# A change to a kernel

A Trainium2 kernel in raw Bass. Each change is traced through the code before it is run; then its result is given, and at the end why.

## The inputs

From the reference program:

~~~python
D_MODEL = 1024
BATCH = 1
SEQ = 512
DEPTH = 2
GRID_W = 64
CTX_LEN = 256
N_EVEN = (DEPTH + 1) // 2
N_ODD = DEPTH // 2
EPS = 1e-6
ROPE_BASE = 10000.0
RET_HEADS = 4
RET_DK = 128
RET_DV = 128
RET_CHUNK = 128
RET_QK = RET_HEADS * RET_DK
RET_VW = RET_HEADS * RET_DV
LRU_WIDTH = 512
LRU_BLOCKS = 8
LRU_BLOCK = LRU_WIDTH // LRU_BLOCKS
LRU_CONV = 4
LRU_C = 8.0
AB_SPLITS = (RET_QK, 2 * RET_QK, 2 * RET_QK + RET_VW, 2 * RET_QK + 2 * RET_VW,
             2 * RET_QK + 2 * RET_VW + LRU_WIDTH)
AB_IN = 2 * RET_QK + 2 * RET_VW + 2 * LRU_WIDTH
AB_MIX = RET_VW + LRU_WIDTH
MLA_HEADS = 16
MLA_NOPE = 64
MLA_ROPE = 32
MLA_V = 64
MLA_Q_RANK = 384
MLA_KV_RANK = 256
MLA_IN = MLA_Q_RANK + MLA_KV_RANK + MLA_ROPE
MLA_Q_BLOCK = 128
MLA_SCALE = (MLA_NOPE + MLA_ROPE) ** -0.5
MOE_GROUPS = 4
MOE_PER_GROUP = 8
MOE_EXPERTS = MOE_GROUPS * MOE_PER_GROUP
MOE_TOPK = 2
MOE_HIDDEN = 512
MOE_BLOCK = 128
kernel_name = 'hybrid_retention_rglru_mla_hmoe_dit'
~~~

The reference program's inputs, by name, type and shape:

~~~text
x: float32 [1, 512, 1024]
c: float32 [1, 1024]
ctx: float32 [1, 256, 1024]
c_ctx: float32 [1024]
ada_w: float32 [2, 1024, 6144]
ada_b: float32 [2, 6144]
norm_g: float32 [2, 2, 1024]
ab_w_in: float32 [1, 1024, 3072]
ab_w_out: float32 [1, 1024, 1024]
ret_decay_logit: float32 [1, 2, 4]
lru_conv_w: float32 [1, 4, 512]
lru_conv_b: float32 [1, 512]
lru_gate_w: float32 [1, 2, 2, 8, 64, 64]
lru_gate_b: float32 [1, 2, 2, 512]
lru_lambda: float32 [1, 2, 512]
mla_w_in: float32 [1, 1024, 672]
mla_q_norm_g: float32 [1, 384]
mla_kv_norm_g: float32 [1, 256]
mla_w_uq: float32 [1, 384, 1536]
mla_w_ukv: float32 [1, 256, 2048]
mla_w_out: float32 [1, 1024, 1024]
moe_group_w: float32 [2, 1024, 4]
moe_group_b: float32 [2, 4]
moe_expert_w: float32 [2, 1024, 32]
moe_expert_b: float32 [2, 32]
moe_w_gate: float32 [2, 32, 1024, 512]
moe_w_up: float32 [2, 32, 1024, 512]
moe_w_down: float32 [2, 32, 512, 1024]
final_norm_g: float32 [1024]
~~~

## The kernel

This version passes the check below. Parts that the changes do not touch are left out, as marked.

~~~python
import math
from contextlib import ExitStack
import numpy as np
import concourse.bass as bass
from concourse import mybir
F32 = mybir.dt.float32
I32 = mybir.dt.int32
ALU = mybir.AluOpType
ACT = mybir.ActivationFunctionType
AX = mybir.AxisListType.X
P = 128
DM = 1024
# ... lines 13 to 16 left out
KD = DM // P
# ... lines 18 to 22 left out
RH, RD = 4, 128
# ... lines 24 to 33 left out
E = G * EPG
HID = 512
HT_N = HID // P
# ... lines 37 to 39 left out
class Chain:
    def __init__(self, eng, sem, base=0):
        self.eng, self.sem, self.n = eng, sem, base
    def __call__(self, ins):
        self.n += 1
        ins.then_inc(self.sem, 1)
        self.eng.wait_ge(self.sem, self.n)
# ... lines 47 to 74 left out
def constants(nc, c):
    with Scope(nc, "const") as s:
# ... lines 77 to 79 left out
        def _(pool):
            nc.gpsimd.memset(c.ident[:], 0.0).then_inc(zeroed, 1)
            nc.gpsimd.memset(c.ones[:], 1.0).then_inc(zeroed, 1)
            pool.wait_ge(zeroed, 2)
            nc.gpsimd.affine_select(out=c.ident[:], in_=c.ident[:], compare_op=ALU.not_equal, fill=1.0,
# ... lines 85 to 88 left out
def adaln(nc, c, a, k):
# ... lines 90 to 95 left out
    with Scope(nc, "ada") as s:
# ... lines 97 to 107 left out
        norm = NormModulate(nc, c, a, s, 0, 0, 0, lambda eng, t: eng.wait_ge(c.x_ready, 16 * NT), pairs=2)
        block = s.block()
        def store_mods(eng, l, r0, r1, sem):
            for st in range(2):
                eng.dma_start(c.mods[st, l].rearrange("(r j n) -> j r n", j=4, n=512)[:, r0:r1],
# ... lines 113 to 137 left out
        def _(act):
# ... lines 139 to 150 left out
            nc.scalar.activation(sT[:, :, 0:2], craw[:].rearrange("p s k -> p k s"), ACT.Silu).then_inc(silu_done, 1)
# ... lines 152 to 232 left out
class NormModulate(RowNorm):
    def __init__(self, nc, c, a, s, layer, sub, t0, x_ready, h_out=None, sb=None, hT_free=None,
# ... lines 235 to 237 left out
        self.layer, self.sub, self.h_out, self.hT_free = layer, sub, h_out, hT_free
# ... lines 239 to 249 left out
        self.m_ready, self.m_done, self.scaled, self.h_done, self.tr_done, self.ev_act, self.ev_dve = (
# ... lines 251 to 255 left out
    def load_gains(self, sp):
        sp.dma_start(self.g[:], self.a["norm_g"][self.layer, self.sub:self.sub + 1, :]
                     .to_broadcast([P, DM])).then_inc(self.g_ready, 16)
    def load_shift_scale(self, sp):
        for st in self.streams:
            sp.dma_start(self.mb[:, st].rearrange("p r n -> p (r n)"),
                         self.c.mods[st, self.layer:self.layer + 1, self.sub * 3 * DM:(self.sub * 3 + 2) * DM]
                         .to_broadcast([P, 2 * DM])).then_inc(self.m_ready, 16)
    def load_router(self, sp):
        a, layer = self.a, self.layer
        sp.dma_start(self.rw[:, :, 0:G], a["moe_group_w"][layer].rearrange("(k p) n -> p k n", p=P)).then_inc(self.rw_ready, 16)
        sp.dma_start(self.rw[:, :, G:], a["moe_expert_w"][layer].rearrange("(k p) n -> p k n", p=P)).then_inc(self.rw_ready, 16)
        sp.dma_start(self.rb[:, 0:G], a["moe_group_b"][layer:layer + 1, :].to_broadcast([P, G])).then_inc(self.rw_ready, 16)
        sp.dma_start(self.rb[:, G:], a["moe_expert_b"][layer:layer + 1, :].to_broadcast([P, E])).then_inc(self.rw_ready, 16)
    def logits(self, pe, t):
# ... lines 271 to 274 left out
        for k in range(KD):
            last = self.nc.tensor.matmul(self.lps[:, t, :], self.c.hT[:, k, t * P:(t + 1) * P], self.rw[:, k, :],
# ... lines 277 to 283 left out
    def store(self, sp):
        if self.h_out is None:
            return
        for t in range(self.T):
            sp.wait_ge(self.h_done, t + 1)
# ... lines 289 to 312 left out
    def shift(self, pool, t):
# ... lines 314 to 316 left out
        self.nc.gpsimd.tensor_add(h, h, self.mb[:, st, 0, :]).then_inc(self.h_done, 1)
    def bank(self, t, half):
        return self.tp[2 * (t % self.pairs) + half]
    def transpose(self, pe, t):
        pe.wait_ge(self.h_done, t + 1)
        for half in range(2):
            if t >= self.pairs:
                pe.wait_ge(self.ev_dve if half else self.ev_act, t - self.pairs + 1)
            for j in range(4):
                k = 4 * half + j
                last = self.nc.tensor.transpose(self.bank(t, half)[:, j, :], self.h[:, t % self.HB, k * P:(k + 1) * P],
                                                self.c.ident[:])
            last.then_inc(self.tr_done, 1)
    def first_half(self, act, t):
# ... lines 331 to 333 left out
        self.nc.scalar.copy(self.c.hT[:, 0:4, t * P:(t + 1) * P], self.bank(t, 0)[:]).then_inc(self.ev_act, 1)
    def second_half(self, eng, t, copy=None):
        if t == 0 and self.hT_free:
            self.hT_free(eng)
        eng.wait_ge(self.tr_done, 2 * t + 2)
        (copy or self.nc.vector.tensor_copy)(self.c.hT[:, 4:8, t * P:(t + 1) * P], self.bank(t, 1)[:]).then_inc(self.ev_dve, 1)
# ... lines 340 to 347 left out
U_CTX = PADL
U_LAT = PADL + CTX + PADR + PADL
U_LEN = U_LAT + SEQ + PADR
def ab_project(nc, c, a, k, hT, rows, u, yT):
    with Scope(nc, "abp") as s:
# ... lines 353 to 359 left out
        R, I = ([s.sb(f"{n}{i}", [P, TOK]) for i in range(2)] for n in "ri")
# ... lines 361 to 371 left out
        gps = [s.ps(f"gps{i}", [P, 512]) for i in range(4)]
# ... lines 373 to 384 left out
        C = len(channel_groups)
        UNITS = [(d, ct) for d in range(2) for ct in range(LT)]
        BEFORE = [3 + j * (len(groups) - C - 4) // len(UNITS) for j in range(len(UNITS))]
        def copied(i):
            if i < C:
                return (ev_dve, i // 2 + 1) if i % 2 else (ev_act, i // 2 + 1)
            return ev_act, C // 2 + i - C + 1
        def channels_out(copy, i):
            b, (ct, o, n) = groups[i]
            at = (U_LAT if o else U_CTX) if b == 4 else o
            return copy((u if b == 4 else yT)[:, ct, at:at + n], ps[i % RB][:, 0:n])
        @block.sync
        def _(sp):
            def block_of(n):
                b = BLOCKS_IN_ORDER[n]
                sp.dma_start(w[n % S][:], a["ab_w_in"][0, :, b * 512:(b + 1) * 512]
                             .rearrange("(k p) n -> p k n", p=P)).then_inc(w_ready[n % S], 16)
            block_of(0)
            for t in range(CONV):
                sp.dma_start(cw[:, t, :], a["lru_conv_w"][0, t].rearrange("(c p) -> p c", p=P),
                             allow_slow_non_contiguous=True).then_inc(p_ready, 16)
            sp.dma_start(cw[:, CONV, :], a["lru_conv_b"][0].rearrange("(c p) -> p c", p=P),
                         allow_slow_non_contiguous=True).then_inc(p_ready, 16)
            block_of(1)
            sp.dma_start(cs[:], a["ret_cs"]).then_inc(cs_ready, 16)
            for dg in range(4):
                sp.dma_start(gb[:, dg, :], a["lru_gate_b"][0, dg // 2, dg % 2].rearrange("(c p) -> p c", p=P),
                             allow_slow_non_contiguous=True).then_inc(p_ready, 16)
            sp.wait_ge(gw_zero, 1)
            for dg in range(4):
                for half in range(2):
                    src = a["lru_gate_w"][0, dg // 2, dg % 2].rearrange("(c b) i j -> b i c j", b=2)
                    sp.dma_start(gw[half * LB:(half + 1) * LB, dg, :, half * LB:(half + 1) * LB],
                                 src[half]).then_inc(gw_ready, 16)
            for n in range(2, 6):
                sp.wait_ge(w_free, n - S + 1)
# ... lines 421 to 427 stand in the diff
        @block.gpsimd
        def _(pool):
            link = Chain(pool, pchain)
            nc.gpsimd.memset(u[:], 0.0).then_inc(cleared, 1)
            nc.gpsimd.memset(gw[:], 0.0).then_inc(gw_zero, 1)
            nc.gpsimd.memset(zero[:], 0.0).then_inc(z_set, 1)
            pool.wait_ge(y_ready, 1)
            for ct in range(LT):
                y = yT[:, ct, :]
                link(nc.gpsimd.tensor_tensor(gt[:], y, y, ALU.mult))
                link(nc.gpsimd.tensor_scalar(gt[:], gt[:], 0.044715, 1.0, ALU.mult, ALU.add))
                nc.gpsimd.tensor_tensor(gt[:], gt[:], y, ALU.mult).then_inc(y_in, 1)
                pool.wait_ge(y_out, ct + 1)
                link(nc.gpsimd.tensor_scalar(gt[:], gt[:], 0.5, 0.5, ALU.mult, ALU.add))
                nc.gpsimd.tensor_tensor(y, y, gt[:], ALU.mult).then_inc(gelu_done, 1)
                pool.wait_ge(gelu_done, ct + 1)
            pool.wait_ge(cs_ready, 16)
            for n, (b, lo) in enumerate((b, lo) for b in range(2) for lo in (0, L2)):
                pool.wait_ge(*copied(C + (b + 1) * NT - 1))
                x = rows[:, b, CT + lo:CT + lo + L2, :].rearrange("p t (h two n) -> p t h two n", h=RH, two=2)
                x1, x2 = x[:, :, :, 0, :], x[:, :, :, 1, :]
                co, si = (cs[:, i, lo:lo + L2, None, :].to_broadcast([P, L2, RH, RD // 2]) for i in range(2))
                link(nc.gpsimd.tensor_tensor(t1[:], x1, si, ALU.mult))
                link(nc.gpsimd.tensor_tensor(t2, x2, si, ALU.mult))
                link(nc.gpsimd.tensor_tensor(x1, x1, co, ALU.mult))
                link(nc.gpsimd.tensor_tensor(x2, x2, co, ALU.mult))
                link(nc.gpsimd.tensor_tensor(x1, x1, t2, ALU.subtract))
                nc.gpsimd.tensor_tensor(x2, x2, t1[:], ALU.add).then_inc(rotated, 1)
                pool.wait_ge(rotated, n + 1)
        @block.tensor
        def _(pe):
            for i, (b, what) in enumerate(groups):
                n = BLOCKS_IN_ORDER.index(b)
                if i == 0 or groups[i - 1][0] != b:
                    pe.wait_ge(w_ready[n % S], 16 * (n // S + 1))
                if i >= RB:
                    pe.wait_ge(*copied(i - RB))
                for kk in range(KD):
                    if i >= C:
                        last = nc.tensor.matmul(ps[i % RB][:], hT[:, kk, what * P:(what + 1) * P], w[n % S][:, kk, :],
                                                start=(kk == 0), stop=(kk == KD - 1))
                    else:
                        ct, o, m = what
                        last = nc.tensor.matmul(ps[i % RB][:, 0:m], w[n % S][:, kk, ct * P:(ct + 1) * P],
                                                hT[:, kk, o:o + m], start=(kk == 0), stop=(kk == KD - 1))
# ... lines 473 to 476 left out
                if i - C + 1 in BEFORE:
# ... lines 478 to 483 left out
                    for g in range(2):
                        for e, (o, m) in enumerate(PARTS):
                            last = nc.tensor.matmul(gps[2 * g + e][:, 0:m], gw[:, 2 * d + g, ct, :], x[:, ct, o:o + m],
# ... lines 487 to 489 left out
        def _(act):
            act.wait_ge(cleared, 1)
            for i in range(0, C, 2):
                act.wait_ge(mm, i + 1)
                channels_out(nc.scalar.copy, i).then_inc(ev_act, 1)
            act.wait_ge(p_ready, 16 * (CONV + 5))
            act.wait_ge(n4_done, 1)
            def row_groups(lo, hi):
                for i in range(C + lo, C + hi):
# ... lines 499 to 502 left out
                    else:
                        nc.scalar.copy(rows[:, b, t, :], ps[i % RB][:]).then_inc(ev_act, 1)
            for j, (d, ct) in enumerate(UNITS):
# ... lines 506 to 509 left out
                for g in range(2):
                    for e, (o, m) in enumerate(PARTS):
                        nc.scalar.activation((R, I)[g][j % 2][:, o:o + m], gps[2 * g + e][:, 0:m], ACT.Sigmoid,
# ... lines 513 to 644 left out
def retention(nc, c, a, k, rows, qT, kT, w, w_ready, gate, gate_ready, ms):
    ORDER = (list(range(NT)), list(range(CT))[::-1] + list(range(CT, NT))[::-1])
    with Scope(nc, "ret") as s:
# ... lines 648 to 652 left out
        up = [s.ps(f"up{d}", [P, RH, RD]) for d in range(2)]
# ... lines 654 to 679 left out
        def _(pe):
            def transposes(t):
                for x, ps, ev, tr in ((q_t, tq, evq, trq), (k_t, tk, evk, trk)):
                    if t >= 1:
                        pe.wait_ge(ev, t)
                    for h in range(RH):
                        last = nc.tensor.transpose(ps[:, h, :], x[:, t, h * RD:(h + 1) * RD], c.ident[:])
# ... lines 687 to 689 left out
            for n in range(NT - 1):
                for d in range(2):
# ... lines 692 to 695 left out
                    for h in range(RH):
                        last = nc.tensor.matmul(up[d][:, h, :], k_t[:, t, h * RD:(h + 1) * RD], vz[d][:, h, :],
# ... lines 698 to 724 left out
        def _(act):
            for t in range(NT):
                act.wait_ge(trq, t + 1)
                nc.scalar.copy(qT[:, :, t * P:(t + 1) * P], tq[:]).then_inc(evq, 1)
                act.wait_ge(trk, t + 1)
                nc.scalar.copy(kT[:, :, t * P:(t + 1) * P], tk[:]).then_inc(evk, 1)
            nc.scalar.activation(rows[:, 3], rows[:, 3], ACT.Silu).then_inc(tail, 1)
            for t in range(NT):
                act.wait_ge(o_done, t + 1)
                nc.scalar.copy(rows[:, 0, t, :].rearrange("p (h e) -> p h e", h=RH), op[t % 2][:]).then_inc(o_ev, 1)
        @block.vector
        def _(dve):
# ... lines 737 to 742 left out
            for n in range(NT - 1):
                for d in range(2):
                    t, nxt = ORDER[d][n], ORDER[d][n + 1]
                    dve.wait_ge(u_done, 2 * n + d + 1)
                    if n == 0:
                        V.tensor_copy(st[:, d, nxt], up[d][:]).then_inc(st_done, 1)
                    else:
# ... lines 750 to 752 left out
                        V.tensor_tensor(st[:, d, nxt], st[:, d, nxt], up[d][:], ALU.add).then_inc(st_done, 1)
# ... lines 754 to 765 left out
def ab_output(nc, c, a, gate, rows, yT, w, w_ready, ms):
    with Scope(nc, "abo") as s:
        rT = rows[:, 2].rearrange("p t n -> p (t n)").rearrange("p (h n) -> p h n", h=RH)
        sg = rows[:, 3]
# ... lines 770 to 776 left out
        norm = NormModulate(nc, c, a, s, 0, 1, 0, lambda eng, t: eng.wait_ge(x_done, 2 * t + 2), c.h_rows,
# ... lines 778 to 786 left out
        def _(act):
            act.wait_ge(norm.eps_set, 1)
            nc.scalar.activation(root[:], ms[:], ACT.Sqrt, scale=1.0 / RD, bias=norm.eps[:]).then_inc(root_done, 1)
            for t in range(NT):
                act.wait_ge(tr, t + 1)
                nc.scalar.copy(rT[:, :, t * P:(t + 1) * P], tp[t % 2][:]).then_inc(tr_ev, 1)
# ... lines 793 to 798 left out
        def _(dve):
# ... lines 800 to 804 left out
            for t in range(NT):
# ... lines 806 to 808 left out
                V.tensor_tensor(ret[:, t], ret[:, t], sg[:, t], ALU.mult).then_inc(r_done, 1)
# ... lines 810 to 824 left out
        def _(pe):
            for t in range(NT):
# ... lines 827 to 829 left out
                for h in range(RH):
                    last = nc.tensor.transpose(tp[t % 2][:, h, :], ret[:, t, h * RD:(h + 1) * RD], c.ident[:])
# ... lines 832 to 861 left out
def load_gates(sp, c, gate, ready, layer, sub, streams):
    for st in range(streams):
        sp.dma_start(gate[:, st], c.mods[st, layer:layer + 1, (sub * 3 + 2) * DM:(sub * 3 + 3) * DM]
                     .to_broadcast([P, DM])).then_inc(ready, 16)
def ab_layer(nc, c, a, k):
    with Scope(nc, "ab") as s:
        rows = s.sb("rows", [P, 4, NT, QK])
        yT = s.sb("yT", [P, LT, TOK])
        with Scope(nc, "abh") as s2:
            u = s2.sb("u", [P, LT, U_LEN])
            ab_project(nc, c, a, k, c.hT, rows, u, yT)
# ... lines 873 to 877 left out
        qT, kT = c.hT[:, 0:RH, :], c.hT[:, RH:2 * RH, :]
        retention(nc, c, a, k, rows, qT, kT, w, w_ready, gate, gate_ready, ms)
        ab_output(nc, c, a, gate, rows, yT, w, w_ready, ms)
def mla_latents(nc, c, a, hT, k):
    IN = QR + KVR + ROPE
    L = NT - CT
    with Scope(nc, "mlat") as s:
# ... lines 885 to 911 left out
        def _(pe):
            pe.wait_ge(k.w_in_ready, 16)
            for t in range(NT):
                if t >= 2:
                    pe.wait_ge(ev, t - 1)
                for k_ in range(KD):
                    if t >= CT:
                        nc.tensor.matmul(ps[t % 2][:, 0, 0:QR], hT[:, k_, t * P:(t + 1) * P], w[:, k_, 0:QR],
                                         start=(k_ == 0), stop=(k_ == KD - 1))
                for k_ in range(KD):
                    last = nc.tensor.matmul(ps[t % 2][:, 1, 0:KVR + ROPE], hT[:, k_, t * P:(t + 1) * P], w[:, k_, QR:],
                                            start=(k_ == 0), stop=(k_ == KD - 1))
                last.then_inc(mm, 1)
            for t in range(NT):
# ... lines 926 to 928 left out
                if t >= CT:
                    for j in range(QR // P):
                        last = nc.tensor.transpose(tq[:, j, :], p[:, t, j * P:(j + 1) * P], c.ident[:])
# ... lines 932 to 934 left out
                for j in range(KVR // P):
                    last = nc.tensor.transpose(tk[:, j, :], p[:, t, QR + j * P:QR + (j + 1) * P], c.ident[:])
# ... lines 937 to 939 left out
                nc.tensor.transpose(tr_[0:ROPE, 0, :], p[:, t, QR + KVR:], c.ident[:]).then_inc(rtr, 1)
# ... lines 941 to 999 left out
def mla_heads(nc, c, a, k):
# ... lines 1001 to 1003 left out
    with Scope(nc, "mhead") as s:
# ... lines 1005 to 1017 left out
        def copy_out(eng_copy, eng_scale, i, kind, x, b):
            bank = ps[i % 8]
            if kind == "v":
                return [eng_copy(k.V[:, x, b * 512:(b + 1) * 512], bank[:])]
            if kind == "q":
                return [eng_copy(q[:, x, b * 512:(b + 1) * 512], bank[:])]
            if kind == "k":
                return [eng_copy(k.KT[0:NOPE, x + j, b * HALF:(b + 1) * HALF], bank[64 * j:64 * j + NOPE, 0:HALF])
                        for j in range(2)]
            return [eng_scale(k.QT[0:QD, x, :], bank[0:QD, :])]
# ... lines 1028 to 1036 left out
        def _(pe):
            pe.wait_ge(k.heads_ready, 32)
            wv = wkv[:].rearrange("p k (h two n) -> p k h two n", two=2, n=VD)
            for i, (kind, x, b) in enumerate(groups):
                bank = ps[i % 8]
                if i >= 8:
                    pe.wait_ge(evs[i % 2], (i - 8) // 2 + 1)
                if kind == "v":
                    for j in range(KVR // P):
                        last = nc.tensor.matmul(bank[:], k.ckT[:, j, x * P:(x + 1) * P], wv[:, j, b * 8:(b + 1) * 8, 1, :],
                                                start=(j == 0), stop=(j == KVR // P - 1))
                elif kind == "q":
                    for j in range(QR // P):
                        last = nc.tensor.matmul(bank[:], k.cqT[:, j, x * P:(x + 1) * P], wq[:, j, b * 512:(b + 1) * 512],
                                                start=(j == 0), stop=(j == QR // P - 1))
                elif kind == "k":
                    for j in range(KVR // P):
                        for e in range(2):
                            last = nc.tensor.matmul(bank[64 * e:64 * e + NOPE, 0:HALF], wv[:, j, x + e, 0, :],
                                                    k.ckT[:, j, b * HALF:(b + 1) * HALF],
                                                    start=(j == 0), stop=(j == KVR // P - 1))
                else:
                    pe.wait_ge(rot, L)
                    for t in range(L):
                        last = nc.tensor.transpose(bank[0:QD, t * P:(t + 1) * P], q[:, t, x * QD:(x + 1) * QD], c.ident[:])
                last.then_inc(mm, 1)
        @block.scalar
        def _(act):
            for i in range(0, len(groups), 2):
                act.wait_ge(mm, i + 1)
                copies = copy_out(nc.scalar.copy, lambda o, x: nc.scalar.mul(o, x, MLA_SCALE), i, *groups[i])
# ... lines 1068 to 1092 left out
def attention(nc, c, a, k):
# ... lines 1094 to 1097 left out
    with Scope(nc, "att") as s:
# ... lines 1099 to 1116 left out
        def _(pe):
# ... lines 1118 to 1136 left out
            for n in range(N):
# ... lines 1138 to 1140 left out
                for b, ev in ((0, ev_a), (1, ev_d)):
                    if n >= 1:
                        pe.wait_ge(ev, n)
                    for j in range(3):
                        kt = 3 * b + j
                        last = nc.tensor.transpose(tp[b][:, j, :], pr[n % 2][:, kt * P:(kt + 1) * P], c.ident[:])
# ... lines 1147 to 1151 left out
        def _(act):
            for n in range(N):
# ... lines 1154 to 1161 left out
                nc.scalar.copy(pT[n % 2][:, 0:3, :], tp[0][:]).then_inc(ev_a, 1)
# ... lines 1163 to 1190 left out
def mla_output(nc, c, a, k):
    L = NT - CT
    with Scope(nc, "mlao") as s:
# ... lines 1194 to 1200 left out
        norm = NormModulate(nc, c, a, s, 1, 1, CT, lambda eng, t: eng.wait_ge(x_done, 2 * t + 2), c.h_rows,
                            carve(k.KT[:].rearrange("p h n -> p (h n)")), lambda eng: eng.wait_ge(tr, 2 * L),
# ... lines 1203 to 1210 left out
        def _(pe):
            for n in range(2 * L):
# ... lines 1213 to 1215 left out
                for j in range(4):
                    m = 4 * half + j
                    last = nc.tensor.transpose(tp[n % 2][:, j, :], O[:, t, m * P:(m + 1) * P], c.ident[:])
# ... lines 1219 to 1239 left out
        def _(act):
            for n in range(2 * L):
                t, half = divmod(n, 2)
                act.wait_ge(tr, n + 1)
                nc.scalar.copy(oT[:, 4 * half:4 * half + 4, t * P:(t + 1) * P], tp[n % 2][:]).then_inc(ev, 1)
# ... lines 1245 to 1278 left out
def mla_layer(nc, c, a, k):
    L = NT - CT
    with Scope(nc, "mlak") as s:
        k.gate = s.sb("gate", [P, 1, DM])
        k.gate_ready, k.heads_ready, k.wo_ready = (s.sem(n) for n in ("gate_ready", "heads_ready", "wo_ready"))
        k.q = c.hT[:].rearrange("p k n -> p (k n)").rearrange("p (t n) -> p t n", t=L)
        k.O = k.q[:, :, 0:AH * VD]
        k.QT = s.sb("QT", [P, AH, L * P])
        with Scope(nc, "mlaw") as s1:
            k.wq = s1.sb("wq", [P, QR // P, AH * (NOPE + ROPE)])
            k.wkv = s1.sb("wkv", [P, KVR // P, AH * (NOPE + VD)])
            mla_latents(nc, c, a, c.hT, k)
# ... lines 1291 to 1295 left out
def routing(nc, c, a, layer, t0, r, prefetch):
# ... lines 1297 to 1300 left out
    with Scope(nc, f"route{layer}") as s:
        take = carve(c.hT[:].rearrange("p k n -> p (k n)"))
# ... lines 1303 to 1307 left out
        both = take("both", [P, T, E])
        pos, nb, hot, block_of = (take(n, [P, T, E]) for n in ("pos", "nb", "hot", "block_of"))
        chosen = take("chosen", [P, 2, T * E])
        row, blk = (take(n, [P, 2 * T]) for n in ("row", "blk"))
# ... lines 1312 to 1352 left out
        def _(dve):
# ... lines 1354 to 1363 left out
            gtop, best, e1, e2, wt = t1
# ... lines 1365 to 1394 left out
            link(V.tensor_tensor(block_of, block_of, ioE[:, None, :].to_broadcast([P, T, E]), ALU.add))
            link(V.tensor_tensor(block_of, block_of, nb, ALU.add))
            link(V.scalar_tensor_tensor(out=pos, in0=nb, scalar=-float(CAP), in1=pos, op0=ALU.mult, op1=ALU.add))
            for of, into in ((pos, row), (block_of, blk)):
                flat = of.rearrange("p t e -> p (t e)")
                link(V.tensor_tensor(chosen, pick, flat[:, None, :].to_broadcast([P, 2, T * E]), ALU.mult))
                link(V.tensor_reduce(into, chosen.rearrange("p k (t e) -> p (k t) e", e=E), AX, ALU.add))
            V.tensor_tensor(row_hot, iop[:, None, :].to_broadcast([P, 2 * T, P]),
                            row[:, :, None].to_broadcast([P, 2 * T, P]), ALU.is_equal).then_inc(hots_done, 1)
            link(V.tensor_tensor(blk_hot, iob[:, None, :].to_broadcast([P, 2 * T, NB]),
                                 blk[:, :, None].to_broadcast([P, 2 * T, NB]), ALU.is_equal))
            for k in range(2):
                half = blk_hot[:, k * T:(k + 1) * T, :]
                ins = V.tensor_tensor(half, half, tokid[:, :, None].to_broadcast([P, T, NB]), ALU.mult)
                ins.then_inc(hots_done, 1) if k else link(ins)
            link(V.scalar_tensor_tensor(out=r.slot[:, 0:2 * T], in0=blk, scalar=float(CAP), in1=row,
                                        op0=ALU.mult, op1=ALU.add))
            link(V.tensor_tensor(oute, ends[:, None, :].to_broadcast([P, OVB, E]),
                                 iob[:, 0:OVB, None].to_broadcast([P, OVB, E]), ALU.is_le))
            link(V.tensor_reduce(ove[:, 0:OVB], oute, AX, ALU.add))
            link(V.tensor_scalar(ove[:, 0:OVB], ove[:, 0:OVB], float(E - 1), None, ALU.min))
            link(V.tensor_copy(ove[:, OVB:OVB + 1], ends[:, E - 1:E]))
            link(V.tensor_copy(r.more[:, 0:OVB + 1], ove))
            link(V.tensor_copy(r.cnt[:], cnt))
            dve.wait_ge(list_done, 1)
            link(V.tensor_copy(r.tok[:, 0:NB], lps[:]))
def expert_weights(s, slots):
    w = Box()
    w.g = [s.sb(f"wg{i}", [P, KD, HID]) for i in range(slots)]
    w.u = [s.sb(f"wu{i}", [P, KD, HID]) for i in range(slots)]
    w.d = [s.sb(f"wd{i}", [P, HT_N, DM]) for i in range(slots)]
    w.gu_ready = [s.sem(f"gu_ready{i}") for i in range(slots)]
    w.d_ready = [s.sem(f"d_ready{i}") for i in range(slots)]
    return w
def load_gate_up(sp, a, layer, w, e, q):
    for buf, name in ((w.g, "moe_w_gate"), (w.u, "moe_w_up")):
# ... lines 1431 to 1443 stand in the diff
        take = carve(c.hT[:].rearrange("p k n -> p (k n)"))
        xg = [take("xg", [P, DM]) for _ in range(S)]
        xT = take("xT", [P, KD, P])
        sg = take("sg", [P, HID])
# ... lines 1448 to 1454 stand in the diff
        yps = [s.ps(f"yps{i}", [P, 512]) for i in range(2)]
        x_ready = [s.sem(f"x_ready{i}") for i in range(S)]
        y_free = [s.sem(f"y_free{i}") for i in range(S)]
        (gu_used, d_used, idx_done, xg_set, xg_free, xt_act, xt_dve, xtr, sg_done, h_done, htr, ht_done,
         y_act, y_dve) = (s.sem(n) for n in (
             "gu_used", "d_used", "idx_done", "xg_set", "xg_free", "xt_act", "xt_dve", "xtr", "sg_done",
             "h_done", "htr", "ht_done", "y_act", "y_dve"))
        block = s.block()
        ys = c.ys.rearrange("(b p) n -> b p n", p=P)
        def turns(eng, turn):
            with eng.Fori(0, LOOPS) as i:
                for q in range(S):
                    turn(i * S + q, q, i)
            for n in range(LOOPS * S, E):
# ... lines 1469 to 1478 stand in the diff
            load_gate_up(sp, a, layer, w, S - 1, S - 1)
            load_down(sp, a, layer, w, S - 1, S - 1)
            def turn(n, q, i):
                sp.wait_ge(gu_used, n + 1)
                load_gate_up(sp, a, layer, w, n + S, q)
                sp.wait_ge(d_used, n + 1)
                load_down(sp, a, layer, w, n + S, q)
            with sp.Fori(0, E // S - 1) as i:
                for q in range(S):
                    turn(i * S + q, q, i)
            for n in range((E // S - 1) * S, E - S):
                turn(n, n % S, n // S)
        @block.gpsimd
        def _(pool):
            nc.gpsimd.memset(spare[:], 0.0)
            for x in xg:
                nc.gpsimd.memset(x, 0.0).then_inc(xg_set, 1)
            pool.wait_ge(xg_set, S)
            def turn(n, q, i):
                pool.wait_ge(xg_free, n + 1)
                nc.gpsimd.tensor_copy(idx[q][:], r.tok[:, bass.ds(n, 1)]).then_inc(idx_done, 1)
                pool.wait_ge(idx_done, n + 1)
                nc.gpsimd.tensor_tensor(spare[:], spare[:], spare[:], ALU.add)
                def gather(rows):
                    nc.gpsimd.indirect_dma_start(xg[q][0:rows, :], None, c.h_rows[:, :],
                                                 bass.IndirectOffsetOnAxis(idx[q][0:rows, :], 0)).then_inc(x_ready[q], 16)
                by_rows(pool, n, gather)
            turns(pool, turn)
        @block.tensor
        def _(pe):
            pe.sem_inc(xg_free, S)
            def x_transposes(n, q, i):
                pe.wait_ge(x_ready[q], i * 16 + 16)
                pe.wait_ge(xt_act, n + 1)
                pe.wait_ge(xt_dve, n + 1)
                for k in range(KD):
                    last = nc.tensor.transpose(xps[k // 4][:, k % 4, :], x_by[q][:, k, :], c.ident[:])
                last.then_inc(xtr, 1)
            def turn(n, q, i, more=True):
                x = xT
                def up(rows):
                    pe.wait_ge(w.gu_ready[q], i * 32 + 32)
                    pe.wait_ge(xt_act, n + 2)
# ... lines 1522 to 1527 stand in the diff
                                                start=(k == 0), stop=(k == KD - 1))
# ... lines 1529 to 1542 stand in the diff
                        last = nc.tensor.matmul(yps[1][at:at + rows, :], hT[:, k, 0:rows], w.d[q][:, k, 512:1024],
# ... lines 1544 to 1561 stand in the diff
                    turn(i * S + q, q, i)
            for n in range(LOOPS * S, E):
                turn(n, n % S, n // S, more=n + 1 < E)
        @block.scalar
        def _(act):
            act.sem_inc(xt_act, 1)
            act.sem_inc(y_act, 1)
            for free in y_free:
                act.sem_inc(free, 16)
            def x_copy(n, q):
                act.wait_ge(xtr, n + 1)
                nc.scalar.copy(xT[:, 0:4, :], xps[0][:]).then_inc(xt_act, 1)
            def turn(n, q, i, more=True):
                rows = act.value_load(r.cnt[0:1, bass.ds(n, 1)], min_val=0, max_val=TOK)
                def silu(rows):
# ... lines 1577 to 1600 stand in the diff
                    turn(i * S + q, q, i)
            for n in range(LOOPS * S, E):
                turn(n, n % S, n // S, more=n + 1 < E)
            for q in range(S):
                act.wait_ge(y_free[q], 16 * (len(range(q, E, S)) + 1))
        @block.vector
        def _(dve):
            dve.sem_inc(xt_dve, 1)
            dve.sem_inc(h_done, 1)
            dve.sem_inc(ht_done, 1)
            dve.sem_inc(y_dve, 1)
            def x_copy(n, q):
                dve.wait_ge(xtr, n + 1)
                dve.sem_inc(xg_free, 1)
                nc.vector.tensor_copy(xT[:, 4:8, :], xps[1][:]).then_inc(xt_dve, 1)
            def turn(n, q, i, more=True):
                rows = dve.value_load(r.cnt[0:1, bass.ds(n, 1)], min_val=0, max_val=TOK)
                def hidden(rows):
# ... lines 1619 to 1643 stand in the diff
                    turn(i * S + q, q, i)
            for n in range(LOOPS * S, E):
                turn(n, n % S, n // S, more=n + 1 < E)
def further_blocks(nc, c, a, layer, t0, r):
    T = NT - t0
    OVB = T * 2 - 1
    with Scope(nc, f"more{layer}") as s:
        wg, wu = s.sb("wg", [P, KD, HID]), s.sb("wu", [P, KD, HID])
        wd = s.sb("wd", [P, HT_N, DM])
        idx = s.sb("idx", [P, 1], I32)
        spare = s.sb("spare", [1, 1])
        xg = s.sb("xg", [P, DM])
        xT = s.sb("xT", [P, KD, P])
        sg, h = s.sb("sg", [P, HID]), s.sb("h", [P, HID])
        hT = s.sb("hT", [P, HT_N, P])
        y = s.sb("y", [P, DM])
        xps = s.ps("xps", [P, KD, P])
        gps, ups = s.ps("gps", [P, HID]), s.ps("ups", [P, HID])
        hps = s.ps("hps", [P, HT_N, P])
        yps = s.ps("yps", [P, DM])
        w_ready, idx_done, x_ready, xtr, xt, gu, sg_done, h_done, htr, ht, down, y_done, stored = (
            s.sem(n) for n in ("w_ready", "idx_done", "x_ready", "xtr", "xt", "gu", "sg_done", "h_done",
                               "htr", "ht", "down", "y_done", "stored"))
        block = s.block()
        wg_e = a["moe_w_gate"][layer].rearrange("e (k p) n -> e p k n", p=P)
        wu_e = a["moe_w_up"][layer].rearrange("e (k p) n -> e p k n", p=P)
        wd_e = a["moe_w_down"][layer].rearrange("e (k p) n -> e p k n", p=P)
        ys = c.ys.rearrange("(b p) n -> b p n", p=P)
        def asked(eng):
            return eng.value_load(r.more[0:1, OVB:OVB + 1], min_val=0, max_val=OVB)
        @block.sync
        def _(sp):
            num = asked(sp)
            with sp.If(num > 0):
                with sp.Fori(0, OVB) as b:
                    with sp.If(b < num):
                        e = sp.value_load(r.more[0:1, bass.ds(b, 1)], min_val=0, max_val=E - 1)
                        sp.dma_start(wg[:], wg_e[bass.ds(e, 1)].rearrange("o p k n -> (o p) k n")).then_inc(w_ready, 16)
                        sp.dma_start(wu[:], wu_e[bass.ds(e, 1)].rearrange("o p k n -> (o p) k n")).then_inc(w_ready, 16)
                        sp.dma_start(wd[:], wd_e[bass.ds(e, 1)].rearrange("o p k n -> (o p) k n")).then_inc(w_ready, 16)
                        sp.wait_ge(y_done, b + 1)
                        sp.dma_start(ys[bass.ds(b + E, 1)].rearrange("o p n -> (o p) n"), y[:]).then_inc(stored, 16)
        @block.gpsimd
        def _(pool):
            num = asked(pool)
            nc.gpsimd.memset(spare[:], 0.0)
            with pool.If(num > 0):
                with pool.Fori(0, OVB) as b:
                    with pool.If(b < num):
                        nc.gpsimd.tensor_copy(idx[:], r.tok[:, bass.ds(b + E, 1)]).then_inc(idx_done, 1)
                        pool.wait_ge(idx_done, b + 1)
                        nc.gpsimd.tensor_tensor(spare[:], spare[:], spare[:], ALU.add)
                        nc.gpsimd.indirect_dma_start(xg[:], None, c.h_rows[:, :],
                                                     bass.IndirectOffsetOnAxis(idx[:], 0)).then_inc(x_ready, 16)
                        pool.wait_ge(stored, b * 16 + 16)
        @block.tensor
        def _(pe):
            num = asked(pe)
            with pe.If(num > 0):
                with pe.Fori(0, OVB) as b:
                    with pe.If(b < num):
                        pe.wait_ge(x_ready, b * 16 + 16)
                        for k in range(KD):
                            last = nc.tensor.transpose(xps[:, k, :], xg[:, k * P:(k + 1) * P], c.ident[:])
# ... lines 1708 to 1710 left out
                        for k in range(KD):
                            nc.tensor.matmul(gps[:], xT[:, k, :], wg[:, k, :], start=(k == 0), stop=(k == KD - 1))
                        for k in range(KD):
                            last = nc.tensor.matmul(ups[:], xT[:, k, :], wu[:, k, :], start=(k == 0), stop=(k == KD - 1))
                        last.then_inc(gu, 1)
                        pe.wait_ge(h_done, b + 1)
                        for k in range(HT_N):
                            last = nc.tensor.transpose(hps[:, k, :], h[:, k * P:(k + 1) * P], c.ident[:])
                        last.then_inc(htr, 1)
                        pe.wait_ge(ht, b + 1)
                        for half in range(2):
                            for k in range(HT_N):
                                last = nc.tensor.matmul(yps[:, half * 512:(half + 1) * 512], hT[:, k, :],
                                                        wd[:, k, half * 512:(half + 1) * 512],
                                                        start=(k == 0), stop=(k == HT_N - 1))
                        last.then_inc(down, 1)
        @block.scalar
        def _(act):
            num = asked(act)
            with act.If(num > 0):
                with act.Fori(0, OVB) as b:
                    with act.If(b < num):
                        act.wait_ge(gu, b + 1)
                        nc.scalar.activation(sg[:], gps[:], ACT.Silu).then_inc(sg_done, 1)
        @block.vector
        def _(dve):
            num = asked(dve)
            with dve.If(num > 0):
                with dve.Fori(0, OVB) as b:
                    with dve.If(b < num):
                        dve.wait_ge(xtr, b + 1)
                        nc.vector.tensor_copy(xT[:], xps[:]).then_inc(xt, 1)
                        dve.wait_ge(sg_done, b + 1)
                        nc.vector.tensor_tensor(h[:], sg[:], ups[:], ALU.mult).then_inc(h_done, 1)
                        dve.wait_ge(htr, b + 1)
                        nc.vector.tensor_copy(hT[:], hps[:]).then_inc(ht, 1)
                        dve.wait_ge(down, b + 1)
                        nc.vector.tensor_copy(y[:], yps[:]).then_inc(y_done, 1)
def combine(nc, c, a, layer, t0, r, prefetch=None):
    T = NT - t0
    with Scope(nc, f"comb{layer}") as s:
# ... lines 1752 to 1759 left out
        tile_done = lambda eng, t: eng.wait_ge(x_done, t + 1)
        if layer + 1 < DEPTH:
            norm = NormModulate(nc, c, a, s, layer + 1, 0, t0, tile_done, pairs=2)
# ... lines 1763 to 1766 left out
        def _(sp):
            load_gates(sp, c, gate, gate_ready, layer, 1, 1 if t0 else 2)
# ... lines 1769 to 1774 left out
        def _(pool):
            for t in range(T + 1):
                if t < T:
                    if t >= YB:
                        pool.wait_ge(x_done, t - YB + 1)
                    for k in range(2):
                        nc.gpsimd.indirect_dma_start(y[t % YB][k][:], None, c.ys[:, :],
                                                     bass.IndirectOffsetOnAxis(r.slot[:, k * T + t:k * T + t + 1], 0)
# ... lines 1783 to 1788 left out
        def _(act):
# ... lines 1790 to 1792 left out
            for t in range(T + 2):
# ... lines 1794 to 1798 left out
                if t >= 2:
                    norm.first_half(act, t - 2)
                    norm.second_half(act, t - 2, nc.scalar.copy)
# ... lines 1802 to 1833 left out
    r.more = s.sb("more", [P, 2 * NT], I32)
# ... lines 1835 to 1839 left out
def moe_rows(nc, c, a, layer, t0, r):
    with Scope(nc, f"moew{layer}") as s:
        w = expert_weights(s, 3)
        def first(sp):
            for e in range(len(w.g) - 1):
                load_gate_up(sp, a, layer, w, e, e)
                load_down(sp, a, layer, w, e, e)
        routing(nc, c, a, layer, t0, r, first)
        experts(nc, c, a, layer, t0, r, w)
    further_blocks(nc, c, a, layer, t0, r)
class Box:
    pass
class FinalNorm(RowNorm):
# ... lines 1853 to 1875 left out
    def second_half(self, eng, t, copy):
        pass
def backbone(nc, a, out):
# ... lines 1879 to 1884 left out
    with Scope(nc, "all") as s:
        c.X = s.sb("X", [P, NT, DM])
        c.hT = s.sb("hT", [P, KD, TOK])
        c.lg = s.sb("lg", [P, NT, ROUTES])
        c.ident, c.ones, c.before = (s.sb(n, [P, P]) for n in ("ident", "ones", "before"))
# ... lines 1890 to 1893 left out
            k.sp = s1.sb("sp", [P, 2 * RH + 2 * LT])
# ... lines 1895 to 1908 left out
_INS = ['x', 'c', 'ctx', 'c_ctx', 'ada_w', 'ada_b', 'norm_g', 'ab_w_in', 'ab_w_out', 'ret_decay_logit',
        'lru_conv_w', 'lru_conv_b', 'lru_gate_w', 'lru_gate_b', 'lru_lambda', 'mla_w_in', 'mla_q_norm_g',
        'mla_kv_norm_g', 'mla_w_uq', 'mla_w_ukv', 'mla_w_out', 'moe_group_w', 'moe_group_b', 'moe_expert_w',
        'moe_expert_b', 'moe_w_gate', 'moe_w_up', 'moe_w_down', 'final_norm_g']
# ... lines 1913 to 1922 left out
        both = np.stack([np.cos(ang), np.sin(ang)]).astype(np.float32)
# ... lines 1924 to 1940 left out
~~~

## The check

Each version is built for the chip and then run in the instruction-level simulator with its race detector on. The run must end, and the outputs must be finite and agree with the reference within bounds. A version can fail by a data race, a semaphore race, a deadlock, NaN or inf, wrong values, a read of memory that it has not written, or a refusal by the build. The simulator fills memory that was never written with NaN and refuses most reads of bytes that still belong to an earlier tile. The race detector takes semaphore waits and drains, with what follows from them, as order. Queue order serves between TensorE's matmuls and transposes, except in the row-tile case below; on another engine it does not order a compute instruction's write after an earlier compute instruction's read, whatever the distance. It also counts as data races, when nothing orders them, two engines on one PSUM bank and 32-partition quadrant, reads included; two matmuls from different row tiles of one tiling mode into one bank and quadrant; and two Pool instructions in which different Q7 cores both read or both write the same 16 partitions, the cores being counted from each operand's start partition. A wait on an engine's compute instruction covers its earlier compute instructions. Most reads of SBUF or PSUM bytes last written under another tensor's name are refused, padding included.

## Change 1, to the kernel above

~~~diff
--- before.py
+++ after.py
@@ -421,7 +421,7 @@
                 block_of(n)
             sp.wait_ge(z_set, 1)
             for b in range(BLOCKS):
-                lo = 0 if b >= E else P // 2
+                lo = 0 if b >= E else P // 4
                 sp.dma_start(c.ys[b * P + lo:(b + 1) * P, :].rearrange("p (a n) -> p a n", a=4),
                              zero[lo:, None, :].to_broadcast([P - lo, 4, DM // 4])).then_inc(z_stored, 16)
             sp.wait_ge(z_stored, 16 * BLOCKS)
@@ -1431,13 +1431,15 @@
         src = a[name][layer].rearrange("e (p k) n -> e p (k n)", p=P)[bass.ds(e, 1)]
         sp.dma_start(buf[q][:].rearrange("p k n -> p (k n)"), src.rearrange("o p m -> (o p) m")).then_inc(w.gu_ready[q], 16)
 def load_down(sp, a, layer, w, e, q):
-    src = a["moe_w_down"][layer].rearrange("e (p k) n -> e p (k n)", p=P)[bass.ds(e, 1)]
-    sp.dma_start(w.d[q][:].rearrange("p k n -> p (k n)"), src.rearrange("o p m -> (o p) m")).then_inc(w.d_ready[q], 16)
+    src = a["moe_w_down"][layer].rearrange("e (k p two) n -> e p k (two n)", p=P, two=2)[bass.ds(e, 1)]
+    sp.dma_start(w.d[q][:].rearrange("p (k two) n -> p k (two n)", two=2),
+                 src.rearrange("o p k n -> (o p) k n")).then_inc(w.d_ready[q], 16)
 def experts(nc, c, a, layer, t0, r, w):
     with Scope(nc, f"exp{layer}") as s:
         S = len(w.g)
         LOOPS = (E - 1) // S
-        H = P // 2
+        H, Q = P // 2, P // 4
+        HC = HID // 2
         idx = [s.sb(f"idx{i}", [P, 1], I32) for i in range(S)]
         y = [s.sb(f"y{i}", [P, DM]) for i in range(S)]
         spare = s.sb("spare", [1, 1])
@@ -1448,7 +1450,7 @@
         h = take("h", [P, HID])
         hT = take("hT", [P, HT_N, P])
         x_by = [x.rearrange("r (p k) -> r k p", k=KD) for x in xg]
-        h_by = h.rearrange("r (p k) -> r k p", k=HT_N)
+        h_by = h.rearrange("r (k p two) -> r k two p", p=P, two=2)
         xps = [s.ps(f"xps{i}", [P, 4, P]) for i in range(2)]
         gps, ups = s.ps("gps", [P, HID]), s.ps("ups", [P, HID])
         hps = s.ps("hps", [P, HT_N, P])
@@ -1469,10 +1471,15 @@
                 turn(n, n % S, n // S)
         def by_rows(eng, n, work):
             rows = eng.value_load(r.cnt[0:1, bass.ds(n, 1)], min_val=0, max_val=TOK)
+            sized(eng, rows, work)
+        def sized(eng, rows, work):
             with eng.If(rows > H):
                 work(P)
             with eng.Else():
-                work(H)
+                with eng.If(rows > Q):
+                    work(H)
+                with eng.Else():
+                    work(Q)
         @block.sync
         def _(sp):
             sp.wait_ge(x_ready[0], 16)
@@ -1522,6 +1529,15 @@
                     pe.wait_ge(xt_dve, n + 2)
                     pe.wait_ge(h_done, n + 1)
                     at = 0 if rows == P else H
+                    if rows == Q:
+                        for k in range(KD):
+                            for bank, wt, lo in ((gps, w.g[q], 0), (ups, w.u[q], H)):
+                                for j in range(2):
+                                    last = nc.tensor.matmul(bank[lo + j * Q:lo + (j + 1) * Q, 0:HC], x[:, k, 0:Q],
+                                                            wt[:, k, j * HC:(j + 1) * HC],
+                                                            start=(k == 0), stop=(k == KD - 1))
+                        last.then_inc(gu_used, 1)
+                        return
                     for k in range(KD):
                         nc.tensor.matmul(gps[0:rows, :], x[:, k, 0:rows], w.g[q][:, k, :], start=(k == 0), stop=(k == KD - 1))
                         last = nc.tensor.matmul(ups[at:at + rows, :], x[:, k, 0:rows], w.u[q][:, k, :],
@@ -1529,14 +1545,26 @@
                     last.then_inc(gu_used, 1)
                 def down(rows):
                     at = 0 if rows == P else H
-                    for k in range(HT_N):
-                        last = nc.tensor.transpose(hps[:, k, 0:rows], h_by[at:at + rows, k, :],
-                                                   c.ident[at:at + rows, at:at + rows])
+                    if rows == Q:
+                        for k in range(2):
+                            last = nc.tensor.transpose(hps[:, k, 0:H], h_by[H:P, 0, k, :], c.ident[H:P, H:P])
+                    else:
+                        for k in range(HT_N):
+                            last = nc.tensor.transpose(hps[:, k, 0:rows], h_by[at:at + rows, k // 2, k % 2, :],
+                                                       c.ident[at:at + rows, at:at + rows])
                     last.then_inc(htr, 1)
                     pe.wait_ge(w.d_ready[q], i * 16 + 16)
                     pe.wait_ge(ht_done, n + 2)
                     pe.wait_ge(y_act, n + 1)
                     pe.wait_ge(y_dve, n + 1)
+                    if rows == Q:
+                        for k in range(HT_N):
+                            for j in range(4):
+                                last = nc.tensor.matmul(yps[j // 2][j * Q:(j + 1) * Q, 0:HC], hT[:, k, 0:Q],
+                                                        w.d[q][:, k, j * HC:(j + 1) * HC],
+                                                        start=(k == 0), stop=(k == HT_N - 1))
+                        last.then_inc(d_used, 1)
+                        return
                     for k in range(HT_N):
                         nc.tensor.matmul(yps[0][0:rows, :], hT[:, k, 0:rows], w.d[q][:, k, 0:512],
                                          start=(k == 0), stop=(k == HT_N - 1))
@@ -1544,18 +1572,12 @@
                                                 start=(k == 0), stop=(k == HT_N - 1))
                     last.then_inc(d_used, 1)
                 rows = pe.value_load(r.cnt[0:1, bass.ds(n, 1)], min_val=0, max_val=TOK)
-                with pe.If(rows > H):
-                    up(P)
-                with pe.Else():
-                    up(H)
+                sized(pe, rows, up)
                 if more:
                     x_transposes(n + 1, (q + 1) % S, i + (q + 1) // S)
                 pe.wait_ge(h_done, n + 2)
                 pe.wait_ge(ht_done, n + 1)
-                with pe.If(rows > H):
-                    down(P)
-                with pe.Else():
-                    down(H)
+                sized(pe, rows, down)
             x_transposes(0, 0, 0)
             with pe.Fori(0, LOOPS) as i:
                 for q in range(S):
@@ -1577,24 +1599,25 @@
                     at = 0 if rows == P else H
                     act.wait_ge(gu_used, n + 1)
                     act.wait_ge(h_done, n + 1)
+                    if rows == Q:
+                        nc.scalar.activation(sg[H:P, 0:HC], gps[0:H, 0:HC], ACT.Silu).then_inc(sg_done, 1)
+                        return
                     nc.scalar.activation(sg[at:at + rows, :], gps[0:rows, :], ACT.Silu).then_inc(sg_done, 1)
                 def rows_out(rows):
                     act.wait_ge(d_used, n + 1)
                     act.wait_ge(y_free[q], i * 16 + 16)
-                    nc.scalar.copy(y[q][0:rows, 0:512], yps[0][0:rows, :]).then_inc(y_act, 1)
+                    if rows == Q:
+                        nc.scalar.copy(y[q][0:Q, 0:HC], yps[0][0:Q, 0:HC])
+                        nc.scalar.copy(y[q][0:Q, HC:2 * HC], yps[0][Q:2 * Q, 0:HC]).then_inc(y_act, 1)
+                    else:
+                        nc.scalar.copy(y[q][0:rows, 0:512], yps[0][0:rows, :]).then_inc(y_act, 1)
                     act.wait_ge(y_act, n + 2)
                     act.wait_ge(y_dve, n + 2)
                     act.dma_start(ys[bass.ds(n, 1), 0:rows].rearrange("o p n -> (o p) n"), y[q][0:rows, :]).then_inc(y_free[q], 16)
-                with act.If(rows > H):
-                    silu(P)
-                with act.Else():
-                    silu(H)
+                sized(act, rows, silu)
                 if more:
                     x_copy(n + 1, (q + 1) % S)
-                with act.If(rows > H):
-                    rows_out(P)
-                with act.Else():
-                    rows_out(H)
+                sized(act, rows, rows_out)
             x_copy(0, 0)
             with act.Fori(0, LOOPS) as i:
                 for q in range(S):
@@ -1619,25 +1642,30 @@
                     at = 0 if rows == P else H
                     dve.wait_ge(gu_used, n + 1)
                     dve.wait_ge(sg_done, n + 1)
+                    if rows == Q:
+                        nc.vector.tensor_tensor(h[H:P, 0:HC], sg[H:P, 0:HC], ups[H:P, 0:HC], ALU.mult).then_inc(h_done, 1)
+                        return
                     nc.vector.tensor_tensor(h[at:at + rows, :], sg[at:at + rows, :], ups[at:at + rows, :],
                                             ALU.mult).then_inc(h_done, 1)
                 def rows_out(rows):
                     at = 0 if rows == P else H
                     dve.wait_ge(htr, n + 1)
-                    nc.vector.tensor_copy(hT[:, :, 0:rows], hps[:, :, 0:rows]).then_inc(ht_done, 1)
+                    if rows == Q:
+                        nc.vector.tensor_copy(hT.rearrange("p (a b) r -> p b a r", b=2)[:, :, :, 0:Q],
+                                              hps[:, 0:2, 0:H].rearrange("p b (a r) -> p b a r", a=2)).then_inc(ht_done, 1)
+                    else:
+                        nc.vector.tensor_copy(hT[:, :, 0:rows], hps[:, :, 0:rows]).then_inc(ht_done, 1)
                     dve.wait_ge(d_used, n + 1)
                     dve.wait_ge(y_free[q], i * 16 + 16)
+                    if rows == Q:
+                        nc.vector.tensor_copy(y[q][0:Q, 2 * HC:3 * HC], yps[1][H:H + Q, 0:HC])
+                        nc.vector.tensor_copy(y[q][0:Q, 3 * HC:4 * HC], yps[1][H + Q:P, 0:HC]).then_inc(y_dve, 1)
+                        return
                     nc.vector.tensor_copy(y[q][0:rows, 512:1024], yps[1][at:at + rows, :]).then_inc(y_dve, 1)
-                with dve.If(rows > H):
-                    hidden(P)
-                with dve.Else():
-                    hidden(H)
+                sized(dve, rows, hidden)
                 if more:
                     x_copy(n + 1, (q + 1) % S)
-                with dve.If(rows > H):
-                    rows_out(P)
-                with dve.Else():
-                    rows_out(H)
+                sized(dve, rows, rows_out)
             x_copy(0, 0)
             with dve.Fori(0, LOOPS) as i:
                 for q in range(S):
~~~

### Trace

1. Hunks in order.
- ab_project zero stores: `lo` goes from 64 to 32 for blocks below E; touches `c.ys`, `zero`, `z_stored`.
- `load_down`: the row order of `w.d` changes from (p k) to (k p two); `d_ready` is unchanged.
- `experts`: `Q` = 32 and `HC` = 256 are added; `h_by` becomes [r, k, two, p].
- `by_rows` now calls `sized`, a nested If with sizes 128, 64 and 32.
- PE `up` and `down`: a Q branch over `gps`, `ups`, `hps` and `yps`; `gu_used`, `htr`, `d_used`.
- ACT `silu` and `rows_out`: Q branches; `sg`, `y`, `sg_done`, `y_act`, `y_free`.
- DVE `hidden` and `rows_out`: Q branches; `h`, `hT`, `y`, `h_done`, `ht_done`, `y_dve`.

2. Zero stores. `zero[lo:, None, :].to_broadcast([P - lo, 4, DM // 4])` now covers 96 partitions, and the target is rows b*128+32 to b*128+127. Are any `ys` rows left unwritten? Experts store `ys[n, 0:rows]` with rows at least 32, so 0..31 are always written by an expert and 32..127 by the zero store first. The count of stores, and so `16 * BLOCKS`, is unchanged. An expert with 33 to 64 rows overwrites 32..63 in a later scope, and `sp.wait_ge(z_stored, 16 * BLOCKS)` has already seen the zeros land. The gap closes.

3. `load_down`. The source "e (k p two) n" with p=128, two=2 and 512 rows gives k=2, and row = 256k + 2p + two. "(two n)" joins two adjacent 1024-element rows into 2048 contiguous elements. The destination view is [128, 2, 2048] and the source is [128, 2, 2048], with partitions in dim 0 on the SBUF side. So `w.d[p, 2k+two, n]` holds W[256k+2p+two, n]. One DMA, one increment of 16, as `i * 16 + 16` expects.

4. Does the unsized path still match this order? For P or H, slot kk of `hps` takes `h_by[at:at + rows, k // 2, k % 2, :]`, that is hidden column 256(kk//2) + 2p + kk%2. `hT[p, kk]` then meets `w.d[p, kk]`, with the same row number. Example p=5, kk=3: column 267 against row 267. It agrees. `further_blocks` loads its own `wd`, with its own "(k p)" order, so it is not affected.

5. `sized` on four engines. Each loads `r.cnt[0:1, n]` and tests rows > 64, then rows > 32, so all four choose the same branch; a count of 0 takes Q and a count above 128 takes P. `sized` is defined before any engine block runs, so `by_rows` finds it. Whether the builder takes an If inside an Else is not visible in the diff; the printed code already nests If in Fori in If, and nothing printed forbids it.

6. Pool gather in Q: `xg[q][0:32, :]` with `idx[q][0:32, :]`, one increment of 16 on `x_ready[q]`. `x_transposes` still reads all 128 rows of `xg`. Are rows 32..127 written? `nc.gpsimd.memset(x, 0.0)` fills every `xg`, and `xg_set` is waited for. Later turns leave finite older rows there, whose columns of `xT` the Q branch never uses (`x[:, k, 0:Q]`).

7. PE `up` in Q. Stationary [128, 32], moving [128, 256], and outputs `bank[lo + j*32 : lo + (j+1)*32, 0:256]`: gps at partitions 0 and 32, ups at 64 and 96. The Trainium skill's TensorE page gives column tiles at start partitions 0/32/64/96, so each output is a legal column tile; 256 fp32 fit one bank. Could interleaved groups clear each other's written bits? j=0 and j=1 share the bank gps but sit in quadrants 0 and 1. The skill's PSUM page makes `first_mm` clear the bank in the quadrants written, and says that groups in different quadrants of one bank are independent. Eight k's run with start at 0 and stop at 7 in each quadrant. All use 128 contraction rows, so no row tile differs. `last.then_inc(gu_used, 1)` comes once, on the final ups matmul, and covers the earlier ones.

8. Overwriting gps and ups at turn n: `pe.wait_ge(h_done, n + 1)`, with h_done seeded at 1, needs turn n-1's product done, which itself followed `sg_done`. Both readers are finished.

9. ACT `silu` in Q: `sg[64:128, 0:256]` from `gps[0:64, 0:256]`. Row 64+32j+r holds the gate of row r, column 256j+c. ups[64+32j+r, c] holds the same element of up. DVE writes `h[64:128, 0:256]`; sg is SBUF and ups is PSUM, both starting at partition 64, so there is no pair of SBUF inputs in different quadrants and only one PSUM input. Each signals once. Prior use of sg is covered by `act.wait_ge(h_done, n + 1)`; prior reads of h by `dve.wait_ge(gu_used, n + 1)`, since PE issues turn n-1's transposes earlier.

10. PE transposes in Q: two, with input `h_by[64:128, 0, k, :]` (column 2p+k, all below 256, all written) and the identity's diagonal block 64..127. Output is `hps[:, k, 0:64]`, [128, 64]. hps[p, k, 32a+r] = hidden[r, 256a+2p+k]. Both come from the same row tile at 64, as in the H case, so within a Q turn no second row tile meets that bank. The earlier reading of hps is covered by `pe.wait_ge(ht_done, n + 1)`.

11. DVE copy into hT. The destination view "p (a b) r -> p b a r" addresses hT[p, 2a+b, r]; the source is hps[p, b, 32a+r]. So hT[p, 2a+b, r] = hidden[r, 256a+2p+b], whose row in `w.d[p, 2a+b]` is 256a+2p+b. Example a=1, b=0, p=3: 262 on both sides. Shapes are [128, 2, 2, 32] each, with partitions in dim 0 and three free dims. Source bytes are only those two slots' first 64 columns, all written. The overwrite of hT follows `htr`, which stands after turn n-1's down matmuls on PE.

12. PE `down` in Q: `yps[j // 2][j*32:(j+1)*32, 0:256]`: j=0,1 go to yps[0] quadrants 0 and 1; j=2,3 to yps[1] quadrants 2 and 3. Groups again differ by quadrant. It runs after `ht_done, n + 2`, `y_act, n + 1` and `y_dve, n + 1`, and signals `d_used` once, after 16 matmuls.

13. Output copies. ACT: yps[0][0:32] to y columns 0..255, yps[0][32:64] to 256..511. DVE: yps[1][64:96] to 512..767, yps[1][96:128] to 768..1023. This matches j*HC. ACT and DVE read different banks and write different columns. Is the first copy of each pair, carrying no increment, ordered before the store? The increment is on the second, and the check counts a wait on a compute instruction as covering the engine's earlier compute instructions; ACT waits `y_act, n + 2` and `y_dve, n + 2` before the DMA of `y[q][0:32, :]`. Reuse of y[q] waits on `y_free[q]` in both engines ahead of both copies. The pairs overlap in no byte.

14. Counting one Q turn: gu_used 1, sg_done 1, h_done 1, htr 1, ht_done 1, d_used 1, y_act 1, y_dve 1, y_free 16, x_ready 16. These equal the P and H branches. Turn 0, a middle turn 15 (q=0, i=5) and turns 30 and 31 therefore meet the same targets whatever mix of branches runs. In turn 31 `more` is false and only the next-turn prefetch is left out. SP's refill waits on gu_used and d_used, raised by the last reader of each weight slot.

15. A P or H turn following a Q turn reads only what it writes itself: gps, ups, sg, h, hps and hT are all rewritten to the size used, with k==0 starting each accumulation over its own quadrants.

16. No fault is found. The riskiest new access is the interleaved accumulation in four column tiles, closed by `start=(k == 0)` acting on quadrants that no other group of the bank uses; next is the hidden-column permutation, closed by hT[p, 2a+b] and `w.d[p, 2k+two]` naming the same row. The remaining doubt is builder acceptance of the nested Else and of tiles starting at partition 96. The forecast is a pass.

Verdict before the run: it passes the check (chance of passing: 87 in 100).

### Result

The version passed the check. It also gave the right result on a Trainium2 chip.

## Why change 1 passed

A near version failed with a data race:

~~~text
PsumBankConflict: PSUM bank conflict (core 0): PE WRITE(exp0_hps) and the earlier PE WRITE(exp0_hps) both use PSUM bank 4, partitions 0-31, and nothing orders them: the earlier instruction is PE instruction #1089 and engine PE is only synchronized with PE instructions through #1079. PSUM collision: two Tensor Engine matmuls from different row tiles (stationary operands at SBUF partitions 64 and 96, tiling mode 32x128) write the same PSUM bank quadrant (partitions 0-127 and 0-127) without ordering. The PE array runs different row tiles of one tiling mode concurrently; on trn2 this is NRT error 1004 (PSUM_COLLISION) at 4 or more fp32 columns per matmul and silently wrong sums at 1-2 columns.
[cut]
~~~

From that version to this one:

~~~diff
--- before.py
+++ after.py
@@ -422,5 +422,5 @@
             sp.wait_ge(z_set, 1)
             for b in range(BLOCKS):
-                lo = 0 if b >= E else P // 2
+                lo = 0 if b >= E else P // 4
                 sp.dma_start(c.ys[b * P + lo:(b + 1) * P, :].rearrange("p (a n) -> p a n", a=4),
                              zero[lo:, None, :].to_broadcast([P - lo, 4, DM // 4])).then_inc(z_stored, 16)
@@ -1546,10 +1546,9 @@
                 def down(rows):
                     at = 0 if rows == P else H
-                    for k in range(HT_N):
-                        if rows == Q:
-                            lo = H + (k // 2) * Q
-                            last = nc.tensor.transpose(hps[:, k, 0:Q], h_by[lo:lo + Q, 0, k % 2, :],
-                                                       c.ident[lo:lo + Q, lo:lo + Q])
-                        else:
+                    if rows == Q:
+                        for k in range(2):
+                            last = nc.tensor.transpose(hps[:, k, 0:H], h_by[H:P, 0, k, :], c.ident[H:P, H:P])
+                    else:
+                        for k in range(HT_N):
                             last = nc.tensor.transpose(hps[:, k, 0:rows], h_by[at:at + rows, k // 2, k % 2, :],
                                                        c.ident[at:at + rows, at:at + rows])
@@ -1652,5 +1651,9 @@
                     at = 0 if rows == P else H
                     dve.wait_ge(htr, n + 1)
-                    nc.vector.tensor_copy(hT[:, :, 0:rows], hps[:, :, 0:rows]).then_inc(ht_done, 1)
+                    if rows == Q:
+                        nc.vector.tensor_copy(hT.rearrange("p (a b) r -> p b a r", b=2)[:, :, :, 0:Q],
+                                              hps[:, 0:2, 0:H].rearrange("p b (a r) -> p b a r", a=2)).then_inc(ht_done, 1)
+                    else:
+                        nc.vector.tensor_copy(hT[:, :, 0:rows], hps[:, :, 0:rows]).then_inc(ht_done, 1)
                     dve.wait_ge(d_used, n + 1)
                     dve.wait_ge(y_free[q], i * 16 + 16)
~~~

The easiest place to break is the small branch's transposes into `hps`. That tile, [128, 4, 128] in fp32, is 2048 bytes per partition, one bank, so all its transposes share it. The line that keeps it right is `nc.tensor.transpose(hps[:, k, 0:H], h_by[H:P, 0, k, :], c.ident[H:P, H:P])`. Both trips take their operands at partitions 64 to 127, one row tile, and queue order between TensorE instructions then suffices.

The near version used `lo = H + (k // 2) * Q` with 32-row slices: k = 0, 1 start at partition 64 and k = 2, 3 at 96. Nothing waits between them. Its message names row tiles at 64 and 96, tiling mode 32x128, both writing `exp0_hps` in bank 4; the pair is one from each half, likely adjacent trips. The rule is in the message and on the Trainium skill's PSUM page: different row tiles of one tiling mode may not write one bank and quadrant at once.

Two 64-column outputs replace four 32-column ones, so the DVE copy `hT.rearrange("p (a b) r -> p b a r", b=2)` must reorder: hps[p, b, 32a+r] goes to hT[p, 2a+b, r], matching weight row 256a+2p+b. Turns of other sizes are held off by `pe.wait_ge(ht_done, n + 1)`.

The trace in hindsight. The forecast was right. Step 10 decided it: "Both come from the same row tile at 64" is what the near version lacked. Step 11 closes the reorder that follows, and its example recounts: 256 + 2·3 + 0 = 262. Steps 7 and 12 hold too: the groups sharing a bank write different quadrants from one full 128-row contraction. Step 16 ranks the column-tile accumulation first and does not list the `hps` bank among its risks, though the near version broke there. Step 5 left the If inside an Else to the builder, a guess; the pass settles it, along with the outputs starting at partition 96. The chip's right result supports the row tile and the reorder as well.

To carry over. When a matmul or transpose is cut to 32-row operands, list the start partitions of the operands of all instructions writing one PSUM bank and quadrant: different row tiles of one tiling mode need a wait or an explicit drain between them, or one wider slice from a single start, with the evacuating copy reordered to match.
